# A change to a kernel

A Trainium2 kernel in raw Bass. Each change is traced through the code before it is run; then its result is given, and at the end why.

## The inputs

From the reference program:

~~~python
D_MODEL = 1024
BATCH = 1
SEQ = 512
DEPTH = 1
DEC_BATCH = 8
DEC_SEQ = 1
PAST_LEN = 2048
PAGE_SIZE = 128
N_META = 16
HA = 8
DK_A = 128
DV_A = 128
D_A = HA * DV_A
D_QKV_A = 3 * D_A
CONV_W = 4
CHUNK = 64
HB = 8
DH_B = 128
D_B = HB * DH_B
Q_BLOCK = 128
SB_SCALE = DH_B ** -0.5
D_FF = (((8 * D_MODEL + 2) // 3 + 255) // 256) * 256
D_IN = D_QKV_A + D_A + 2 * HA + 3 * D_B + 2 * D_MODEL
EPS = 1e-6
F32 = jnp.float32
kernel_name = 'hybrid_gdn_stickbreaking_decode_step'
_drawn_inputs = setup_inputs
def setup_inputs(seed: int = 0) -> dict:
    key = jax.random.key(seed)
    ks = jax.random.split(key, 24)
    n_pages = PAST_LEN // PAGE_SIZE
    n_phys = (DEC_BATCH * n_pages * 5 + 3) // 4
    def nrm(k, shape, s):
        return jax.random.normal(k, shape, F32) * s
    page_table = jax.random.permutation(ks[6], n_phys)[:DEC_BATCH * n_pages].reshape(
        DEC_BATCH, n_pages).astype(jnp.int32)
    return {
        'x_prompt': nrm(ks[0], (BATCH, SEQ, D_MODEL), 1.0),
        'x_sample': nrm(ks[1], (DEC_BATCH, DEC_SEQ, D_MODEL), 1.0),
        'cache_k': nrm(ks[2], (DEPTH, n_phys, PAGE_SIZE, HB, DH_B), 1.0),
        'cache_v': nrm(ks[3], (DEPTH, n_phys, PAGE_SIZE, HB, DH_B), 1.0),
        'state_rec': nrm(ks[4], (DEPTH, DEC_BATCH, HA, DK_A, DV_A), 0.1),
        'state_conv': nrm(ks[5], (DEPTH, DEC_BATCH, CONV_W - 1, D_QKV_A), 1.0),
        'page_table': page_table,
        'meta_tokens': nrm(ks[7], (N_META, D_MODEL), 1.0),
        'norm_mix': 1.0 + nrm(ks[8], (DEPTH, D_MODEL), 0.01),
        'w_in': nrm(ks[9], (DEPTH, D_MODEL, D_IN), D_MODEL ** -0.5),
        'conv_w': nrm(ks[10], (DEPTH, CONV_W, D_QKV_A), CONV_W ** -0.5),
        'a_log': jnp.log(jax.random.uniform(ks[11], (DEPTH, HA), F32, 1.0, 16.0)),
        'dt_bias': -4.0 + nrm(ks[12], (DEPTH, HA), 0.5),
        'gdn_norm': 1.0 + nrm(ks[13], (DEPTH, DV_A), 0.01),
        'sb_bias': -6.0 + nrm(ks[21], (DEPTH, HB), 0.5),
        'w_pa': nrm(ks[14], (DEPTH, D_A, D_MODEL), D_A ** -0.5),
        'w_pb': nrm(ks[15], (DEPTH, D_B, D_MODEL), D_B ** -0.5),
        'w_o': nrm(ks[16], (DEPTH, D_MODEL, D_MODEL), D_MODEL ** -0.5),
        'norm_ffn': 1.0 + nrm(ks[17], (DEPTH, D_MODEL), 0.01),
        'w_ffn_in': nrm(ks[18], (DEPTH, D_MODEL, 2 * D_FF), D_MODEL ** -0.5),
        'w_ffn_out': nrm(ks[19], (DEPTH, D_FF, D_MODEL), D_FF ** -0.5),
        'norm_final': 1.0 + nrm(ks[20], (D_MODEL,), 0.01),
    }
def setup_inputs(seed=0):
    import zlib
    import numpy as np
    out = dict(_drawn_inputs(seed))
    spreads = {}
    factors = {'norm_mix': 3.907, 'gdn_norm': 8.0, 'sb_bias': 8.0, 'norm_ffn': 8.0, 'norm_final': 5.915}
    for name, (base, spread) in spreads.items():
        noise = np.random.default_rng([zlib.crc32(name.encode()), seed]).standard_normal(out[name].shape)
        drawn = base * np.exp(spread * noise) if base else spread * noise
        out[name] = __import__('jax').numpy.asarray(drawn.astype(out[name].dtype))
    for name, factor in factors.items():
        out[name] = (out[name] * factor).astype(out[name].dtype)
    return out
~~~

## The kernel

This version passes the check below. Parts that the changes do not touch are left out, as marked.

~~~python
from contextlib import ExitStack
import concourse.bass as bass
from concourse import mybir
F32 = mybir.dt.float32
F32R = mybir.dt.float32r
I32 = mybir.dt.int32
ALU = mybir.AluOpType
ACT = mybir.ActivationFunctionType
AX = mybir.AxisListType
P = 128
D = 1024
KT = D // P
META, SEQ, DB = 16, 512, 8
LP = META + SEQ
TOKENS = LP + DB
HALF = TOKENS // 2
KEPT = TOKENS - META
TT = 5
LAST = TOKENS - 4 * P
LASTP = LP - 4 * P
H = 8
PAGES, PAGE = 16, 128
CW = 4
# ... lines 24 to 27 left out
NQKV = 24
# ... lines 29 to 59 left out
READ_COUNT = []
# ... lines 61 to 74 left out
def sb_at(kt, q):
    for k, a, b, bank, col in SB_PIECES:
        if k == kt and a <= q < b:
            return bank, col + q - a, SB_FLAT[bank] + col + q - a
# ... lines 79 to 88 left out
for (_s, _q), _pages in K_PAGES.items():
# ... lines 90 to 92 left out
    elif _s != "att":
        _half, _t = (len(_pages) + 1) // 2, max(KT * 2, KT * _s + 2 * _q - 1)
        K_ISSUE[_t // KT, _t % KT] = K_ISSUE.get((_t // KT, _t % KT), []) + _pages[:_half]
        K_ISSUE[_s, 2 * _q] = K_ISSUE.get((_s, 2 * _q), []) + _pages[_half:]
CONV_ORDER = [*range(H, 2 * H), *range(0, H), *range(2 * H, 3 * H)]
INVERT_AT = {(4, 0): range(0, 9), (4, 1): range(9, 20), (4, 2): range(20, 31)}
# ... lines 99 to 109 stand in the diff
QUAD_TILES += [i for i in range(8 * 6, 8 * 8 + 7) if i not in (8 * 6 + 3, 8 * 7 + 3)]
QUAD_AT = {t: n for n, t in enumerate(QUAD_TILES)}
N_HALF = 2 * V_EARLY * QUADS
# ... lines 113 to 123 left out
for _n in range(N_QUAD):
# ... lines 125 to 127 left out
    elif _n == FIRST_LATE:
# ... lines 129 to 136 left out
def build(nc, io):
    with ExitStack() as ctx:
        def sb(name, shape, dt=F32):
            return ctx.enter_context(nc.sbuf_tensor(name, shape, dt))
# ... lines 141 to 144 left out
        def sem(name):
            return ctx.enter_context(nc.semaphore(name))
# ... lines 147 to 160 left out
        dsuf = sb("dsuf", [P, 2, P])
# ... lines 162 to 165 left out
        tri_le = sb("tri_le", [P, P])
# ... lines 167 to 171 left out
        convw = sb("convw", [P, CW, NQKV])
# ... lines 173 to 179 left out
        R, R2 = twins("R", [P, 21056])
# ... lines 181 to 207 left out
        cT = at(0, NQKV, TOKENS)
        oaT = at(0, H, TOKENS)
        G0 = 3 * A8
        upad = at(G0, 2, 3 + TOKENS)
# ... lines 212 to 220 left out
        PA, X, XT, xtmp = vring[:, 0, :], vring[:, 1, :], vring[:, 0, :], at(G0 + 7 * 1024, 1024)
        PA4, X4 = lsmall[0:H, 128:384], lsmall[0:H, 384:640]
        ksq = lsmall[:, 128:256]
        krs, bvs = [slot(0), slot(1)], [in_heads(kring, 0), in_heads(kring, 1)]
        Lm = {32: in_heads(kring, 2), 64: in_heads(kring, 3)}
        gm, QL, DC, O, osq = slot(6), slot(7), [in_heads(qbc, 0), slot(2)], in_heads(qbc, 1), slot(3)
        vnb, S = in_heads(vacc, 0), in_heads(vacc, 1)
# ... lines 228 to 288 left out
        act_read = sem("act_read")
# ... lines 290 to 305 left out
        cv_first = sem("cv_first")
        up_zero, cv_step, cs_done, raw_c = sem("up_zero"), sem("cv_step"), sem("cs_done"), sem("raw_c")
# ... lines 308 to 311 left out
        gm_ok, dr_mm, dr_ex, dr_ok = sem("gm_ok"), sem("dr_mm"), sem("dr_ex"), sem("dr_ok")
# ... lines 313 to 321 left out
        g_pe, g_act, g_dve, g_pool = (sem(n) for n in ("g_pe", "g_act", "g_dve", "g_pool"))
# ... lines 323 to 334 left out
        def wait_read(eng, t):
            eng.wait_ge(act_read if reader(t) == "act" else dve_read, READ_COUNT[t])
# ... lines 337 to 343 left out
        def split_hi(act, t):
            for p in range(piece_of(t), done(t)):
                n = (pieces[p][3] - pieces[p][2]) * P
                act.wait_ge(w_in_slot[p % RING], slot_value(p))
                nc.scalar.activation(fr(whi[:, p % RING, 0:n]), wring[:, p % RING, 0:n], ACT.Copy).then_inc(w_hi, 1)
# ... lines 349 to 354 left out
        def act_hi(act, i, dst, src):
            if i < 2 * KT:
                act.wait_ge(a_full, i + 1)
            else:
                act.wait_ge(dve_read, READ_COUNT[T_FI + 2 * (i - 2 * KT) + 1])
            nc.scalar.activation(fr(kept(dst)), kept(src), ACT.Copy).then_inc(a_hi, 1)
# ... lines 361 to 377 left out
        def chunk(c):
            return LASTP if c == 4 else P
        LEVELS = {c: (32, 64) if c < 4 else () for c in range(TT)}
# ... lines 381 to 383 left out
        def both(c, *names):
            return [(c,) + (n if isinstance(n, tuple) else (n,)) + (g,) for n in names for g in G2]
        def levels_pe(c):
            return both(c, "kq") + [k for s in LEVELS[c] for k in both(c, ("q1", s), ("up", s))]
        def levels_32(c):
# ... lines 389 to 397 stand in the diff
            more = d < TT
            pe_keys += (both(c, "ks") if c else []) + (both(d, "tk") if more else []) + (both(c, "qs") if c else [])
            pe_keys += (both(d, "tv") if more else []) + both(c, "vn") + (both(d, "dc") if more else [])
            pe_keys += both(c, "kv", "o2") + (levels_pe(d) if more else []) + both(c, "ot")
            act_keys += (both(c, "qs") if c else []) + both(c, "vn") + (both(d, "dc") if more else [])
            act_keys += [(c, "rt")]
            act_keys += [k for s in LEVELS[d] for k in both(d, ("q1", s))] if more else []
            act_keys += both(c, "ot")
            dve_keys += (both(c, "R") if c else []) + (both(d, "kr", "bv") if more else []) + both(c, "S", "o")
            dve_keys += both(d, "qk") if more else []
            dve_keys += [(c, "ss"), (c, "ms"), (c, "rc"), (c, "rq"), (c, "on")]
            dve_keys += levels_32(d) + levels_64(d) if more else []
            pool_keys += both(d, *[("L", s) for s in LEVELS[d]], "cm") if more else []
            pool_keys += [(c + 2, "gm")] if c + 2 < TT else []
            pool_keys += [(c, "sq")]
        PE_AT, ACT_AT, DVE_AT, POOL_AT = counted(pe_keys), counted(act_keys), counted(dve_keys), counted(pool_keys)
# ... lines 414 to 417 left out
        block = ctx.enter_context(nc.Block())
        @block.sync
        def _(sp):
# ... lines 421 to 435 left out
            sp.dma_start(crow[0:CW * NQKV, :], io["conv_w"]).then_inc(par_in, 16)
# ... lines 437 to 510 left out
            def get_problems():
# ... lines 512 to 514 left out
                sp.dma_start(PA4, a4dram[:, :]).then_inc(a_in, 16)
            def put_inverse():
                sp.wait_ge(x_ok, 1)
                sp.dma_start(xdram[0][:, :], X).then_inc(x_out, 16)
                sp.wait_ge(x_ok, 2)
                sp.dma_start(xdram[1][:, :], XT).then_inc(x_out, 16)
                sp.wait_ge(x_out, 32)
            def get_inverse(c):
                sp.wait_ge(tu_zero, 2 * (c + 1))
                for blk in range(4):
                    o, r = 32 * blk, 32 * c + 8 * blk
                    for i, buf in ((0, Tm[c % 2]), (1, Um[c % 2])):
                        sp.dma_start(buf[o:o + 32, :, o:o + 32],
                                     xdram[i][r:r + 8, :].rearrange("h (i j) -> i h j", j=32)).then_inc(tu_in[c], 16)
            def last_inverse():
                sp.wait_ge(x_ok, 3)
                sp.dma_start(x4dram[:, :], PA4).then_inc(x4_out, 16)
                sp.wait_ge(x4_out, 16)
                sp.dma_start(U4[0:16, :, :], x4dram.rearrange("h (i j) -> i h j", j=16)).then_inc(u4_in, 16)
            def gdn_dma():
# ... lines 535 to 540 left out
                sp.wait_ge(g_act, ACT_AT[4, "ot", 1])
# ... lines 542 to 549 left out
            for s in range(SEGS):
                for j in range(KT):
# ... lines 552 to 573 left out
                        put_blocks(1)
                    if (s, j) == (4, 0):
                        for c in (2, 3, 4):
# ... lines 577 to 582 stand in the diff
                    for i in range(2 * H):
                        for b, p in K_PAGES["att", i]:
                            k_page(b, p)
                        if i == 0:
                            store_kv()
# ... lines 588 to 598 stand in the diff
            for p in range(T_SEG + SEGS * KT + 3, T_O):
                w_load(sp, p)
            sp.wait_ge(r_out, 16 * 5)
# ... lines 602 to 618 left out
        @block.tensor
        def _(pe):
            mm, tr = nc.tensor.matmul, nc.tensor.transpose
# ... lines 622 to 677 left out
            def cumulate(b):
# ... lines 679 to 684 left out
                mm(ps[:, 4, 0:P - H], ones[:, :], dsuf[:, 1, H:P], start=False, stop=True).then_inc(d_cum, 1)
# ... lines 686 to 789 left out
            def conv_rows():
                pe.wait_ge(raw_c, NQKV)
# ... lines 792 to 796 left out
            def decay_blocks(c):
# ... lines 798 to 801 left out
                for g in G2:
                    o = ps[0:n, 5, 64 * g:64 * g + 64] if c == 4 else ps[0:n, 6 + g, 0:4 * n]
                    mm(o, tri_le[0:n, 0:n], gms[c % 2][0:n, 4 * g:4 * g + 4, 0:n], start=True, stop=True)\
                        .then_inc(dr_mm, 1)
            def k_norm(h):
# ... lines 807 to 811 left out
                mm(ps[:, 6 + h % 2, :], ones[:, :], knorm[h % 4], start=True, stop=True).then_inc(kn_ss, 1)
            def k_norm_end():
                pe.wait_ge(kn_sq, H + 1)
                pe.wait_ge(dr_ex, 2 * TT)
                mm(ps[:, 5, 0:P], ones[:, :], ksq, start=True, stop=True).then_inc(kn_ss, 1)
# ... lines 817 to 836 left out
            def q_columns():
                pe.wait_ge(n_act, 1)
                for t in range(TT):
                    n = chunk(t)
                    m = tr(ps[0:n, 7, 8 * t:8 * t + 8], nrow[:, t * P:t * P + n], ident[64:64 + H, 64:64 + H])
                m.then_inc(n_tt, 1)
            def sampled_norm():
                pe.wait_ge(n_sq, H + 1)
                mm(ps[:, 5, 0:P], ones[:, :], qsq[1][:, 0:P], start=True, stop=True).then_inc(n_tt, 1)
# ... lines 846 to 850 left out
            def decays():
                pe.wait_ge(ab_p, 2)
                mm(ps[:, 7, 128:168], tri_le[:, :], gP, start=True, stop=True)
                mm(ps[:, 7, 192:232], tri_gt[:, :], gP, start=True, stop=True)
                mm(ps[:, 7, 256:296], ones[:, :], gP, start=True, stop=True)
                pe.wait_ge(ab_row, 32)
                mm(ps[:, 7, 384:512], ones[0:1, :], srow[0:1, :], start=True, stop=True).then_inc(ab_m, 1)
            def chunks():
                def after(eng, c, *key):
                    sm, at_ = {"act": (g_act, ACT_AT), "dve": (g_dve, DVE_AT), "pool": (g_pool, POOL_AT)}[eng]
                    pe.wait_ge(sm, at_[(c,) + key])
                def heads(g):
                    return range(4 * g, 4 * g + 4)
                def at_head(bank, c, h, w):
# ... lines 865 to 876 stand in the diff
                def decay_columns(c):
# ... lines 878 to 892 stand in the diff
                        m.then_inc(g_pe, 1)
                    if LEVELS[c]:
                        pe.wait_ge(tu_in[c], 128)
# ... lines 896 to 904 stand in the diff
                            m.then_inc(g_pe, 1)
                        w = n // 2
                        for g in G2:
                            after("act", c, "q1", s, g)
                            if s == 32:
                                after("dve", c, "qk", g)
                            else:
                                after("dve", c, "T", 32, g)
                            for h in heads(g):
                                m = mm(at_head(2 + g, c, h, w), T[0:n, h, 0:n], odd(QL[0:n, h:h + 1, 0:n], s)[:, 0],
                                       start=True, stop=True)
                            if s == 32:
                                for h in heads(g):
                                    m = mm(ps[0:n, 2 + g, 256 + (h % 4) * w:256 + (h % 4) * w + w], QL[0:n, h, 0:n],
                                           even(T[0:n, h:h + 1, 0:n], s)[:, 0], start=True, stop=True)
                            m.then_inc(g_pe, 1)
                def state_products(c, name):
                    n, t0 = chunk(c), P * c
                    block, bank = {"ks": (H, 4), "qs": (0, 6)}[name]
# ... lines 924 to 932 left out
                def new_values(c):
                    n = chunk(c)
                    U = Um[c % 2] if LEVELS[c] else U4
# ... lines 936 to 947 left out
                def updates(c):
                    n = chunk(c)
                    for g in G2:
                        after("act", c, "vn", g)
                        for h in heads(g):
                            m = mm(ps[:, 4 + g, (h % 4) * P:(h % 4) * P + P], krs[c % 2][0:n, h, :], vnb[0:n, h, :],
                                   start=True, stop=True)
                        m.then_inc(g_pe, 1)
                    for g in G2:
                        after("dve", c, "qk", g)
                        if c:
                            after("act", c, "qs", g)
                        for h in heads(g):
                            m = mm(at_head(6 + g, c, h, P), DC[c % 2][0:n, h, 0:n], vnb[0:n, h, :], start=True, stop=True)
                        m.then_inc(g_pe, 1)
                def outputs(c):
                    n = chunk(c)
                    after("dve", c, "on")
                    for g in G2:
                        for h in heads(g):
# ... lines 968 to 978 stand in the diff
                    if c:
                        state_products(c, "ks")
                    if more:
                        token_rows(c + 1, "tk")
                    if c:
                        state_products(c, "qs")
                    if more:
                        token_rows(c + 1, "tv")
                    new_values(c)
                    if more:
                        decay_columns(c + 1)
                    updates(c)
                    if more:
                        levels(c + 1)
                    outputs(c)
                pe.wait_ge(g_act, ACT_AT[4, "ot", 1])
                pe.wait_ge(g_dve, DVE_AT[4, "on"])
            def sampled_step(j):
                if j == 1:
                    pe.wait_ge(t_dve, 1)
                    pe.wait_ge(g_act, ACT_AT[4, "ot", 1])
# ... lines 1000 to 1006 left out
                    mm(ps[:, 5, 0:64], ones[:, :], dsm[:, 0, :], start=True, stop=True).then_inc(t_pe, 1)
                if j == 2:
# ... lines 1009 to 1012 left out
                    mm(ps[:, 5, 64:128], ones[:, :], dsm[:, 6, :], start=True, stop=True).then_inc(t_pe, 1)
# ... lines 1014 to 1123 left out
        def _(act):
# ... lines 1125 to 1141 left out
            def read_tile(t, dst, func=ACT.Copy, m=P):
                act.wait_ge(w_used, done(t))
                go(halves(dst[:, first_token(t):TOKENS]), pair(t, m), func).then_inc(act_read, 1)
            def softplus_part(b):
# ... lines 1146 to 1150 left out
                go(de[:, :], de[:, :], ACT.Exp, scale=-1.0).then_inc(d_exp, 1)
                act.wait_ge(d_exp, b + 1)
                go(de[:, :], de[:, :], ACT.Ln, bias=1.0).then_inc(d_ln, 1)
            def weights(b):
                act.wait_ge(d_arg, b + 1)
                go(dw[:, b, :], dz[:, b % 4, :], ACT.Exp).then_inc(d_w, 1)
# ... lines 1157 to 1161 left out
            def put_o(b):
                act.wait_ge(v_sum, b - V_EARLY + 1)
                nc.scalar.copy(obT[:, :, LP + b], ps[:, 5, 0:H]).then_inc(ob_s, 1)
# ... lines 1165 to 1168 left out
            def attend():
                def first(h):
# ... lines 1171 to 1181 left out
                    go(es, es, ACT.Exp, scale=-1.0).then_inc(s_exp, 1)
# ... lines 1183 to 1186 left out
                for h in range(H):
                    act.wait_ge(s_marg, h + 1)
                    go(zs[h % 3], zs[h % 3], ACT.Exp).then_inc(s_w, 1)
# ... lines 1190 to 1194 left out
                    nc.scalar.copy(obT[:, h, META:LP], ps[:, 6, :]).then_inc(s_o, 1)
# ... lines 1196 to 1201 left out
            def put_half(i):
                act.wait_ge(vd_s, i + 1)
                nc.scalar.copy(obT[:, 4 * (i % 2):4 * (i % 2) + 4, LP + i // 2], ps[:, 7, 0:4]).then_inc(vd_o, 1)
            def silu_conv(n):
                act.wait_ge(cv_step, (CW - 1) * (n + 1))
                y = cT[:, CONV_ORDER[n], 0:LP]
                go(y, y, ACT.Silu).then_inc(cs_done, 1)
# ... lines 1209 to 1215 stand in the diff
            def k_square(h):
                act.wait_ge(cs_done, h + 1)
                if h >= 4:
                    act.wait_ge(kn_ok, h - 3)
                go(knorm[h % 4], cT[:, H + h, 0:512], ACT.Square).then_inc(kn_sq, 1)
            def k_square_end():
                act.wait_ge(cs_done, H)
                go(ksq.rearrange("p (h t) -> p h t", h=H), cT[:, H:2 * H, 512:LP], ACT.Square).then_inc(kn_sq, 1)
# ... lines 1224 to 1227 left out
            def k_root(h):
                act.wait_ge(kn_ln, KN_SS[h])
                dst = ksq if h == H else knorm[h % 4]
                go(dst, dst, ACT.Exp, scale=-0.5).then_inc(kn_rt, 1)
            def q_square(h):
                act.wait_ge(cs_done, H + h + 1)
                if h >= 3:
                    act.wait_ge(n_ss, h - 2)
                go(qsq[h % 3], cT[:, h, 0:LP], ACT.Square).then_inc(n_sq, 1)
            def q_rows():
                act.wait_ge(n_ss, H)
                nc.scalar.copy(halves(nrow), ps[0:H, 6:8, 0:LP // 2]).then_inc(n_act, 1)
            def sampled_norm():
                act.wait_ge(sc_step, 7)
                go(cT[:, :, LP:TOKENS], cT[:, :, LP:TOKENS], ACT.Silu).then_inc(cs_done, 1)
                act.wait_ge(cs_done, NQKV + 1)
# ... lines 1244 to 1250 left out
            def decays():
                act.wait_ge(par_in, 16 * 8)
                go(eal[:, 0:H], alog[:, :], ACT.Exp).then_inc(ab_a, 1)
# ... lines 1254 to 1256 left out
                go(tmp2, tmp2, ACT.Exp, scale=-1.0).then_inc(ab_a, 1)
# ... lines 1258 to 1260 left out
            def exp_decays():
                act.wait_ge(ab_m, 1)
                go(eG, ps[:, 7, 128:168], ACT.Exp).then_inc(ab_a, 1)
                go(eR, ps[:, 7, 192:232], ACT.Exp).then_inc(ab_a, 1)
                go(eL, ps[:, 7, 256:296], ACT.Exp).then_inc(ab_a, 1)
                go(dsm[:, 8, :], ps[:, 7, 384:448], ACT.Exp).then_inc(ab_a, 1)
                nc.scalar.copy(dsm[:, 9, :], ps[:, 7, 448:512]).then_inc(ab_a, 1)
            def chunks():
                def after(eng, c, *key):
                    sm, at_ = {"pe": (g_pe, PE_AT), "dve": (g_dve, DVE_AT), "pool": (g_pool, POOL_AT)}[eng]
                    act.wait_ge(sm, at_[(c,) + key])
                def wide(bank, c, w):
                    return ps[0:chunk(c), bank, 0:4 * w].rearrange("p (h j) -> p h j", h=4)
                def decay_columns(c):
                    n = chunk(c)
                    if c == 0:
                        act.wait_ge(k_used, PAGES * DB)
                    if c == 1:
# ... lines 1279 to 1293 stand in the diff
                    if c:
                        for g in G2:
                            after("pe", c, "qs", g)
                            for h in range(4 * g, 4 * g + 4):
                                i = (h % 4) * P
                                m = go(O[0:n, h, :], ps[0:n, 6 + g, i:i + P], ACT.Copy,
                                       scale=eG[0:n, H * c + h:H * c + h + 1])
                            m.then_inc(g_act, 1)
                    for g in G2:
                        after("pe", c, "vn", g)
                        nc.scalar.copy(vnb[0:n, 4 * g:4 * g + 4, :], wide(4 + g, c, P)).then_inc(g_act, 1)
                    if c + 1 < TT:
                        decay_columns(c + 1)
                    after("dve", c, "ms")
                    go(onr[0:n, H:2 * H], onr[0:n, 0:H], ACT.Sqrt, bias=epsc[0:n, :]).then_inc(g_act, 1)
                    if c + 1 < TT:
                        levels(c + 1)
                    for g in G2:
                        after("pe", c, "ot", g)
                        go(oaT[:, 4 * g:4 * g + 4, t0:t0 + n],
                           ps[:, 6 + g, 0:4 * n].rearrange("p (h j) -> p h j", h=4), ACT.Copy,
                           scale=cols[:, 24:25]).then_inc(g_act, 1)
            def sampled_root():
                act.wait_ge(t_pe, 4)
                go(dsm[:, 7, :], ps[:, 5, 64:128], ACT.Identity, scale=1.0 / P, bias=epsc[:, :]).then_inc(t_act, 1)
                act.wait_ge(t_act, 1)
                go(dsm[:, 7, :], dsm[:, 7, :], ACT.Sqrt).then_inc(t_act, 1)
            def sampled_out():
                act.wait_ge(t_dve, T_ON)
                go(oaT[:, :, LP:TOKENS].rearrange("p h b -> p b h"),
                   dsm[:, 5, :].rearrange("p (b h) -> p b h", h=H), ACT.Copy, scale=cols[:, 24:25]).then_inc(t_act, 1)
# ... lines 1325 to 1332 left out
            read_tile(T_AB, abT[:, :], m=2 * H)
            for n in range(KT):
                read_tile(T_Q + n, qbT[:, n, :])
            decays()
            for s in range(SEGS):
                for j in range(KT):
# ... lines 1339 to 1341 left out
                    if (s, j) in SOFT_AT:
                        softplus_part(SOFT_AT[s, j])
                    if (s, j) in WEIGHT_AT:
                        weights(WEIGHT_AT[s, j])
                    if s in (0, 1):
                        read_tile(t, (kbT, vbT)[s][:, j, :])
                    elif s in (2, 3, 4):
# ... lines 1349 to 1373 stand in the diff
                        if n in (11, 12):
                            k_log(2 * n - 18)
# ... lines 1376 to 1379 left out
                            for h in range(4):
                                k_root(h)
# ... lines 1382 to 1387 stand in the diff
                        if n == 22:
                            q_rows()
                    elif s == 5:
# ... lines 1391 to 1393 left out
                        go(halves(kept(ztmp[:, j % 2, :])), pair(t), ACT.Silu).then_inc(act_read, 1)
                    elif s in (6, 8):
                        read_tile(t, (sgA if s == 6 else sgB)[:, j, :], ACT.Sigmoid)
# ... lines 1397 to 1430 left out
            for n in range(FT + 1):
                if n < FT:
                    if n >= 2:
                        act.wait_ge(dve_read, READ_COUNT[T_FI + 2 * (n - 2) + 1])
# ... lines 1435 to 1448 left out
        def _(dve):
# ... lines 1450 to 1545 left out
            def conv(n):
                k = CONV_ORDER[n]
                y = cT[:, k, 0:LP]
                dve.wait_ge(cv_first, n + 1)
                for i in range(1, CW):
                    u, w = upad[:, n % 2, i:i + LP], convw[:, i, k:k + 1]
                    if i > 1:
                        dve.wait_ge(cv_step, (CW - 1) * n + i - 1)
                    v.scalar_tensor_tensor(y, u, w, y, ALU.mult, ALU.add).then_inc(cv_step, 1)
            def conv_sampled():
                y = cT[:, :, LP:TOKENS]
                dve.wait_ge(raw_c, NQKV)
                def w(i):
                    return per_head(convw[:, i, :], DB)
                v.tensor_tensor(y, rawt[:, :, 3:11], w(CW - 1), ALU.mult).then_inc(sc_step, 1)
                cb = cbuf[:, :, :].rearrange("p n (b i) -> p n b i", i=3)
                for i in range(3):
                    dve.wait_ge(sc_step, 1 + 2 * i)
                    v.tensor_tensor(cvt, cb[:, :, :, i], w(i), ALU.mult).then_inc(sc_step, 1)
                    dve.wait_ge(sc_step, 2 + 2 * i)
                    v.tensor_tensor(y, y, cvt, ALU.add).then_inc(sc_step, 1)
# ... lines 1567 to 1577 left out
            def eliminate(a, x, tmp, n, steps, base):
                p = a.shape[0]
                A3, X3, T3 = (b.rearrange("p (i j) -> p i j", j=n) for b in (a, x, tmp))
                for j in steps:
                    lo, w = n - 1 - j, j + 1
                    if base + 2 * j:
                        dve.wait_ge(x_st, base + 2 * j)
                    v.tensor_tensor(T3[:, 0:lo, 0:w], A3[:, j + 1:n, j:j + 1].to_broadcast([p, lo, w]),
                                    X3[:, j:j + 1, 0:w].to_broadcast([p, lo, w]), ALU.mult).then_inc(x_st, 1)
                    dve.wait_ge(x_st, base + 2 * j + 1)
                    v.tensor_tensor(X3[:, j + 1:n, 0:w], X3[:, j + 1:n, 0:w], T3[:, 0:lo, 0:w], ALU.subtract)\
                        .then_inc(x_st, 1)
            def invert(steps):
# ... lines 1591 to 1593 left out
                eliminate(PA, X, xtmp, 32, steps, 0)
                if steps[-1] == 30:
                    dve.wait_ge(x_st, 62)
# ... lines 1597 to 1603 stand in the diff
            def q_columns():
                dve.wait_ge(n_tt, 1)
                dve.wait_ge(n_dve, 1)
                v.tensor_copy(nr_q[:, 0:32], ps[:, 7, 0:32]).then_inc(n_dve, 1)
                v.tensor_copy(nr_q[0:LASTP, 32:40], ps[0:LASTP, 7, 32:40]).then_inc(n_dve, 1)
            def norms():
# ... lines 1610 to 1615 left out
                v.scalar_tensor_tensor(cT[:, 0:H, LP:TOKENS], cT[:, 0:H, LP:TOKENS], SCALE, rs8[:, 0:H, :],
                                       ALU.mult, ALU.mult).then_inc(n_dve, 1)
                v.tensor_tensor(cT[:, H:2 * H, LP:TOKENS], cT[:, H:2 * H, LP:TOKENS], rs8[:, H:2 * H, :], ALU.mult)\
# ... lines 1619 to 1641 left out
            def chunks():
                def after(eng, c, *key):
                    sm, at_ = {"act": (g_act, ACT_AT), "pe": (g_pe, PE_AT), "pool": (g_pool, POOL_AT),
                               "dve": (g_dve, DVE_AT)}[eng]
                    dve.wait_ge(sm, at_[(c,) + key])
                def hs(g):
                    return slice(4 * g, 4 * g + 4)
                def wide(bank, c, w):
                    return ps[0:chunk(c), bank, 0:4 * w].rearrange("p (h j) -> p h j", h=4)
                def token_rows(c):
# ... lines 1652 to 1659 stand in the diff
                                        per_head(bt[0:n, H * c + 4 * g:H * c + 4 * g + 4], P), ALU.mult).then_inc(g_dve, 1)
                def query_products(c):
                    n = chunk(c)
                    for g in G2:
                        after("pe", c, "kq", g)
                        after("pool", c, "cm", g)
                        d = DC[c % 2][0:n, hs(g), 0:n]
                        v.tensor_tensor(d, wide(2 + g, c, n), d, ALU.mult).then_inc(g_dve, 1)
                def levels(c):
                    n, w = chunk(c), chunk(c) // 2
                    T, U = Tm[c % 2], Um[c % 2]
                    def product(g, s, o):
                        return ps[0:n, 2 + g, o:o + 4 * w].rearrange("p (h b s) -> p h b s", h=4, s=s)
                    if not LEVELS[c]:
                        return
                    for g in G2:
                        after("pe", c, "up", 32, g)
                        ue, te = odd(U[:, hs(g), :], 32), even(T[:, hs(g), :], 32)
                        v.tensor_tensor(ue, ue, product(g, 32, 0), ALU.subtract).then_inc(g_dve, 1)
                        v.tensor_tensor(te, te, product(g, 32, 256), ALU.subtract).then_inc(g_dve, 1)
                    for g in G2:
                        after("pe", c, "up", 64, g)
# ... lines 1682 to 1692 stand in the diff
                    if c:
                        for g in G2:
                            after("pe", c, "ks", g)
                            for h in range(4 * g, 4 * g + 4):
                                i = (h % 4) * P
                                b = bvs[c % 2][0:n, h, :]
                                m = v.scalar_tensor_tensor(b, ps[0:n, 4 + g, i:i + P], nbG[0:n, H * c + h:H * c + h + 1],
                                                           b, ALU.mult, ALU.add)
# ... lines 1701 to 1706 stand in the diff
                            for h in range(4 * g, 4 * g + 4):
                                i = (h % 4) * P
                                m = v.scalar_tensor_tensor(S[:, h, :], S[:, h, :], eL[:, H * c + h:H * c + h + 1],
                                                           ps[:, 4 + g, i:i + P], ALU.mult, ALU.add)
                        else:
                            m = v.tensor_copy(S[:, hs(g), :], wide(4 + g, c, P))
                        m.then_inc(g_dve, 1)
                    for g in G2:
                        after("pe", c, "o2", g)
                        if c:
                            after("act", c, "qs", g)
                            m = v.tensor_tensor(O[0:n, hs(g), :], O[0:n, hs(g), :], wide(6 + g, c, P), ALU.add)
                        else:
                            m = v.tensor_copy(O[:, hs(g), :], wide(6 + g, c, P))
# ... lines 1721 to 1737 left out
            def sampled_delta():
# ... lines 1739 to 1747 left out
                qk, kk, t1, vn, t2, o, osq, rs, eg, be = (dsm[:, i, :] for i in range(10))
# ... lines 1749 to 1780 left out
            v.tensor_copy(convw[:, :, :], ps[:, 6, P:P + 96].rearrange("p (i n) -> p i n", i=CW)).then_inc(par_c, 1)
# ... lines 1782 to 1795 left out
            for s in range(SEGS):
# ... lines 1797 to 1799 left out
                if s == 2:
                    dve.wait_ge(qd_out, 16)
                    v.memset(nr_q, 0.0).then_inc(n_dve, 1)
                    v.memset(upad[:, :, 0:CW - 1], 0.0).then_inc(up_zero, 1)
                for q in range(4):
# ... lines 1805 to 1814 left out
                    if s == 7:
                        for j in (2 * q, 2 * q + 1):
                            dve.wait_ge(act_read, READ_COUNT[T_SEG + 6 * KT + j])
# ... lines 1818 to 1830 left out
                    if (s, q) in ARG_AT:
                        chain_arg(ARG_AT[s, q])
# ... lines 1833 to 1838 left out
                    dve.wait_ge(s_av, H)
                    dve.wait_ge(v_out, 16 * 6)
# ... lines 1841 to 1847 stand in the diff
                        v.tensor_copy(convrow_sb[0:11, i, :], ps[0:11, (0, 1, 2, 3, 6, 7)[i], :])\
                            .then_inc(co_c, 1)
                    sampled_delta()
            for n in range(KT):
                dve.wait_ge(act_read, READ_COUNT[T_SEG + 8 * KT + n])
# ... lines 1853 to 1855 left out
                dve.wait_ge(dve_read, READ_COUNT[T_PB + n])
# ... lines 1857 to 1871 left out
            dve.wait_ge(dve_read, READ_COUNT[T_O + KT - 1])
            normalise(1, hT, KT, rstd1)
            for n in range(FT + 1):
# ... lines 1875 to 1880 left out
                if n < FT:
                    dve.wait_ge(act_read, READ_COUNT[T_FI + 2 * n])
# ... lines 1883 to 1892 left out
            dve.wait_ge(dve_read, READ_COUNT[T_FO + KT - 1])
# ... lines 1894 to 1897 left out
        def _(pool):
# ... lines 1899 to 1911 left out
            keep(tri_le[:, :], tri_le[:, :], [[1, P]], 0, -1).then_inc(const_ready, 1)
# ... lines 1913 to 1968 left out
            for n in range(NQKV):
                pool.wait_ge(act_read, READ_COUNT[T_SEG + 2 * KT + n])
                g_.tensor_copy(rawt[:, CONV_ORDER[n], :], upad[:, n % 2, CW - 1 + LP - 3:CW - 1 + TOKENS])\
                    .then_inc(raw_c, 1)
# ... lines 1973 to 1979 left out
                if 3 <= n <= 5:
                    pool.wait_ge(dr_mm, 2 * (n - 2))
# ... lines 1982 to 1995 left out
            def after(eng, c, *key):
                sm, at_ = {"act": (g_act, ACT_AT), "pe": (g_pe, PE_AT), "dve": (g_dve, DVE_AT),
                           "pool": (g_pool, POOL_AT)}[eng]
                pool.wait_ge(sm, at_[(c,) + key])
            def levels(c):
                for s in LEVELS[c]:
                    for g in G2:
                        if c:
                            after("pe", c - 1, "q1", s, g)
                        g_.tensor_tensor(Lm[s][:, 4 * g:4 * g + 4, :], DR[c][:, 4 * g:4 * g + 4, :],
                                         lvl[:, 5 + s // 64, :].unsqueeze(1).to_broadcast([P, 4, P]), ALU.mult)\
                            .then_inc(g_pool, 1)
            def decay_columns(c):
                n = chunk(c)
                for g in G2:
                    after("act", c, "dc", g)
                    d = DC[c % 2][0:n, 4 * g:4 * g + 4, 0:n]
                    keep(d, d, [[0, 4], [1, n]], 0, -1).then_inc(g_pool, 1)
            pool.wait_ge(a_ok, TT)
            pool.wait_ge(k_used, PAGES * DB)
            decay_rows(0, gm).then_inc(g_pool, 1)
# ... lines 2017 to 2021 left out
            decay_rows(1, gm).then_inc(g_pool, 1)
            for c in range(TT):
# ... lines 2024 to 2027 left out
                if c + 2 < TT:
                    after("pe", c + 1, "dc", 1)
                    decay_rows(c + 2, gm).then_inc(g_pool, 1)
# ... lines 2031 to 2046 left out
            for j in range(KT):
                pool.wait_ge(act_read, READ_COUNT[T_SEG + 5 * KT + j])
                g_.tensor_copy(zsv[:, j, :], ztmp[:, j % 2, LP:TOKENS]).then_inc(zs_cp, 1)
                g_.tensor_tensor(oaT[:, j, META:LP], oaT[:, j, META:LP], ztmp[:, j % 2, META:LP], ALU.mult).then_inc(z_done, 1)
# ... lines 2051 to 2056 left out
            g_.tensor_tensor(oaT[:, :, LP:TOKENS], oaT[:, :, LP:TOKENS], zsv[:, :, :], ALU.mult).then_inc(zs_done, 1)
# ... lines 2058 to 2091 left out
~~~

## The check

Each version is built for the chip and then run in the instruction-level simulator with its race detector on. The run must end, and the outputs must be finite and agree with the reference within bounds. A version can fail by a data race, a semaphore race, a deadlock, NaN or inf, wrong values, a read of memory that it has not written, or a refusal by the build. The simulator fills memory that was never written with NaN and refuses most reads of bytes that still belong to an earlier tile.

## Change 1, to the kernel above

~~~diff
--- before.py
+++ after.py
@@ -99,11 +99,11 @@
 KN_SS = {**{h: h + 1 for h in range(H)}, H: H + 1}
 def conv_at(u):
     return T_SEG + 2 * KT + u
-SOFT_AT = {(0, 5): 0, (1, 4): 1, (2, 0): 2, (2, 3): 3, (2, 7): 4, (4, 4): 5, (6, 0): 6, (6, 4): 7}
-SUMS_AT = {(0, 6): 0, (1, 5): 1, (2, 0): 2, (2, 5): 3, (3, 1): 4, (4, 7): 5, (6, 0): 6, (6, 5): 7}
-WEIGHT_AT = {(1, 1): 0, (1, 7): 1, (2, 1): 2, (2, 7): 3, (3, 3): 4, (5, 1): 5, (6, 1): 6, (6, 6): 7}
-SP_AT = {(0, 3): 0, (1, 2): 1, (2, 0): 2, (2, 2): 3, (3, 0): 4, (4, 3): 5, (6, 0): 6, (6, 2): 7}
-ARG_AT = {(1, 0): 0, (1, 3): 1, (2, 0): 2, (2, 3): 3, (3, 1): 4, (4, 3): 5, (6, 0): 6, (6, 2): 7}
+SOFT_AT = {(0, 5): 0, (1, 4): 1, (2, 0): 2, (2, 3): 3, (2, 7): 4, (6, 0): 5, (6, 4): 6, (8, 0): 7}
+SUMS_AT = {(0, 6): 0, (1, 5): 1, (2, 0): 2, (2, 5): 3, (3, 1): 4, (6, 0): 5, (6, 5): 6, (8, 0): 7}
+WEIGHT_AT = {(1, 1): 0, (1, 7): 1, (2, 1): 2, (2, 7): 3, (3, 3): 4, (6, 1): 5, (6, 6): 6, (8, 1): 7}
+SP_AT = {(0, 3): 0, (1, 2): 1, (2, 0): 2, (2, 2): 3, (3, 0): 4, (6, 0): 5, (6, 2): 6, (8, 0): 7}
+ARG_AT = {(1, 0): 0, (1, 3): 1, (2, 0): 2, (2, 3): 3, (3, 1): 4, (6, 0): 5, (6, 2): 6, (8, 0): 7}
 QUADS = 4
 V_EARLY = 2
 QUAD_TILES = [8 * 5 + 2, 8 * 5 + 4, 8 * 5 + 6]
@@ -389,9 +389,9 @@
             return [(c, n, 32, g) for g in G2 for n in ("U", "T")] if LEVELS[c] else []
         def levels_64(c):
             return both(c, ("U", 64)) if LEVELS[c] else []
-        pe_keys = both(0, "tk", "tv", "dc") + levels_pe(0)
+        pe_keys = both(0, "tk", "dc") + levels_pe(0) + both(0, "tv")
         act_keys = both(0, "dc") + both(0, *[("q1", s) for s in LEVELS[0]])
-        dve_keys = both(0, "kr", "bv", "qk") + levels_32(0) + levels_64(0)
+        dve_keys = both(0, "kr", "qk") + levels_32(0) + levels_64(0) + both(0, "bv")
         pool_keys = [(0, "gm")] + both(0, ("L", 32), ("L", 64), "cm") + [(1, "gm")]
         for c in range(TT):
             d = c + 1
@@ -577,6 +577,9 @@
                             put_blocks(c)
                     if (s, j) == (4, 1):
                         get_problems()
+                    if (s, j) == (4, 6):
+                        put_inverse()
+                        get_inverse(0)
                 if s == 1:
                     v_half(0)
                     v_half(1)
@@ -588,11 +591,9 @@
                         if i + 2 < 2 * H:
                             v_half(i + 2)
                 if s == 4:
-                    put_inverse()
-                    get_inverse(0)
                     get_inverse(1)
+                    get_inverse(2)
                     last_inverse()
-                    get_inverse(2)
                     get_inverse(3)
                 if s == 4:
                     gdn_dma()
@@ -865,12 +866,12 @@
                     return ps[0:chunk(c), bank, (h % 4) * w:(h % 4) * w + w]
                 def token_rows(c, name):
                     n, t0 = chunk(c), P * c
-                    block, bank = {"tk": (H, 0), "tv": (2 * H, 2)}[name]
+                    block, bank = {"tk": (H, 0 if c else 4), "tv": (2 * H, 2)}[name]
                     for g in G2:
-                        if c and name == "tk":
+                        if name == "tv":
+                            after("dve", max(c - 1, 0), "U", 64, g)
+                        elif c:
                             after("act", c - 1, "q1", 64, g)
-                        elif c:
-                            after("dve", c - 1, "U", 64, g)
                         for h in heads(g):
                             m = tr(at_head(bank + g, c, h, P), cT[:, block + h, t0:t0 + n], ident[:, :])
                         m.then_inc(g_pe, 1)
@@ -878,15 +879,18 @@
                     n = chunk(c)
                     after("pool", c, "gm")
                     for g in G2:
-                        after("dve", c, "kr", g)
+                        if c:
+                            after("dve", c, "kr", g)
                         for h in heads(g):
-                            m = mm(at_head(g, c, h, n), gm[0:n, h, 0:n], tri_le[0:n, 0:n], start=True, stop=True)
+                            m = mm(at_head(g if c else 6 + g, c, h, n), gm[0:n, h, 0:n], tri_le[0:n, 0:n],
+                                   start=True, stop=True)
                         m.then_inc(g_pe, 1)
                 def levels(c):
                     n, t0 = chunk(c), P * c
                     T, U = Tm[c % 2], Um[c % 2]
                     for g in G2:
-                        after("dve", c, "bv", g)
+                        if c:
+                            after("dve", c, "bv", g)
                         for h in heads(g):
                             m = mm(at_head(2 + g, c, h, n), cT[:, H + h, t0:t0 + n], cT[:, h, t0:t0 + n],
                                    start=True, stop=True)
@@ -896,9 +900,9 @@
                     for s in LEVELS[c]:
                         for g in G2:
                             after("pool", c, "L", s, g)
-                            if s == 32:
+                            if s == 32 and c:
                                 after("act", c, "dc", g)
-                            else:
+                            elif s == 64:
                                 after("dve", c, "U", 32, g)
                             for h in heads(g):
                                 m = mm(at_head(g, c, h, n), Lm[s][0:n, h, 0:n], U[0:n, h, 0:n], start=True, stop=True)
@@ -968,11 +972,13 @@
                             m = tr(ps[:, 6 + g, (h % 4) * n:(h % 4) * n + n], O[0:n, h, :], ident[0:n, 0:n])
                         m.then_inc(g_pe, 1)
                 token_rows(0, "tk")
+                decay_columns(0)
+                levels(0)
                 pe.wait_ge(cs_done, NQKV)
                 token_rows(0, "tv")
-                decay_columns(0)
+                after("act", 0, "dc", 1)
                 q_columns()
-                levels(0)
+                after("dve", 0, "kr", 1)
                 sampled_norm()
                 for c in range(TT):
                     more = c + 1 < TT
@@ -1209,7 +1215,7 @@
             def decay_blocks(c):
                 n = chunk(c)
                 for g in G2:
-                    act.wait_ge(dr_mm, 2 * c + g + 1)
+                    act.wait_ge(dr_mm, 2 * TT if c == 4 else 2 * c + g + 1)
                     src = ps[0:n, 5, 64 * g:64 * g + 64] if c == 4 else ps[0:n, 6 + g, 0:4 * n]
                     go(DR[c][0:n, 4 * g:4 * g + 4, 0:n], src.rearrange("p (h j) -> p h j", h=4), ACT.Exp)\
                         .then_inc(dr_ex, 1)
@@ -1279,15 +1285,15 @@
                         after("pool", 0, "L", 64, 1)
                     for g in G2:
                         after("pe", c, "dc", g)
-                        go(DC[c % 2][0:n, 4 * g:4 * g + 4, 0:n], wide(g, c, n), ACT.Exp).then_inc(g_act, 1)
+                        go(DC[c % 2][0:n, 4 * g:4 * g + 4, 0:n], wide(g if c else 6 + g, c, n), ACT.Exp).then_inc(g_act, 1)
                 def levels(c):
                     for s in LEVELS[c]:
                         for g in G2:
                             after("pe", c, "q1", s, g)
                             nc.scalar.copy(QL[:, 4 * g:4 * g + 4, :], wide(g, c, P)).then_inc(g_act, 1)
                 decay_columns(0)
+                levels(0)
                 sampled_norm()
-                levels(0)
                 norm_roots()
                 for c in range(TT):
                     n, t0 = chunk(c), P * c
@@ -1349,25 +1355,10 @@
                         if n == 0:
                             act.wait_ge(v_out, 16 * 6)
                             act.wait_ge(up_zero, 1)
-                        if n >= 2:
-                            act.wait_ge(cv_step, (CW - 1) * (n - 1))
-                            act.wait_ge(raw_c, n - 1)
-                        read_tile(t, upad[:, n % 2, CW - 1:CW - 1 + TOKENS])
-                        act.wait_ge(act_read, READ_COUNT[t])
-                        k = CONV_ORDER[n]
-                        go(cT[:, k, 0:LP], upad[:, n % 2, 0:LP], ACT.Copy, scale=convw[:, 0, k:k + 1]).then_inc(cv_first, 1)
-                        if n % 2 and n >= 3:
-                            silu_conv(n - 3)
-                            silu_conv(n - 2)
                         if 3 <= n <= 6:
                             decay_blocks(n - 3)
                         if n == 6:
                             decay_blocks(4)
-                        if n in (5, 9):
-                            for h in range(n - 5, n - 1):
-                                k_square(h)
-                        if n == 9:
-                            k_square_end()
                         if n in (7, 8):
                             k_log(2 * n - 14)
                             k_log(2 * n - 13)
@@ -1382,6 +1373,21 @@
                         if n == 12:
                             for h in range(4, H + 1):
                                 k_root(h)
+                        if n >= 2:
+                            act.wait_ge(cv_step, (CW - 1) * (n - 1))
+                            act.wait_ge(raw_c, n - 1)
+                        read_tile(t, upad[:, n % 2, CW - 1:CW - 1 + TOKENS])
+                        act.wait_ge(act_read, READ_COUNT[t])
+                        k = CONV_ORDER[n]
+                        go(cT[:, k, 0:LP], upad[:, n % 2, 0:LP], ACT.Copy, scale=convw[:, 0, k:k + 1]).then_inc(cv_first, 1)
+                        if n % 2 and n >= 3:
+                            silu_conv(n - 3)
+                            silu_conv(n - 2)
+                        if n in (5, 9):
+                            for h in range(n - 5, n - 1):
+                                k_square(h)
+                        if n == 9:
+                            k_square_end()
                         if 17 <= n <= 20:
                             q_square(2 * n - 34)
                             q_square(2 * n - 33)
@@ -1597,7 +1603,7 @@
                     v.tensor_copy(XT.rearrange("p (j i) -> p j i", i=32), X.rearrange("p (i j) -> p j i", j=32))\
                         .then_inc(x_ok, 2)
             def invert_last():
-                eliminate(PA4, X4, xtmp[0:H, 0:256], 16, range(15), 62)
+                eliminate(PA4, X4, dsuf[0:H, :, :].rearrange("p a n -> p (a n)"), 16, range(15), 62)
                 dve.wait_ge(x_st, 62 + 30)
                 v.tensor_copy(PA4.rearrange("p (j i) -> p j i", i=16), X4.rearrange("p (i j) -> p j i", j=16))\
                     .then_inc(x_ok, 1)
@@ -1652,8 +1658,10 @@
                     n = chunk(c)
                     for g in G2:
                         after("pe", c, "tk", g)
-                        v.tensor_tensor(krs[c % 2][0:n, hs(g), :], wide(g, c, P),
+                        v.tensor_tensor(krs[c % 2][0:n, hs(g), :], wide(g if c else 4 + g, c, P),
                                         per_head(eR[0:n, H * c + 4 * g:H * c + 4 * g + 4], P), ALU.mult).then_inc(g_dve, 1)
+                def value_rows(c):
+                    n = chunk(c)
                     for g in G2:
                         after("pe", c, "tv", g)
                         v.tensor_tensor(bvs[c % 2][0:n, hs(g), :], wide(2 + g, c, P),
@@ -1682,11 +1690,13 @@
                         ue = odd(U[:, hs(g), :], 64)
                         v.tensor_tensor(ue, ue, product(g, 64, 0), ALU.subtract).then_inc(g_dve, 1)
                 dve.wait_ge(raw_c, NQKV)
+                dve.wait_ge(cv_step, (CW - 1) * NQKV)
                 token_rows(0)
                 query_products(0)
+                levels(0)
+                value_rows(0)
+                q_columns()
                 conv_sampled()
-                q_columns()
-                levels(0)
                 norms()
                 for c in range(TT):
                     n = chunk(c)
@@ -1701,6 +1711,9 @@
                             m.then_inc(g_dve, 1)
                     if c + 1 < TT:
                         token_rows(c + 1)
+                        value_rows(c + 1)
+                    if c == 1:
+                        invert_last()
                     for g in G2:
                         after("pe", c, "kv", g)
                         if c:
@@ -1841,7 +1854,6 @@
                 if s == 4:
                     conv(NQKV - 2)
                     conv(NQKV - 1)
-                    invert_last()
                     chunks()
                     for i in range(6):
                         dve.wait_ge(co_t, i + 1)
~~~

### Trace

1. Hunks in order.
 - Tables: the sampled-attention stages of blocks 5, 6, 7 go to (6,0..), (6,2..6), (8,0..1).
 - Key lists: chunk 0 becomes tk, dc, levels, tv on PE and kr, qk, levels, bv on DVE.
 - SP: `put_inverse`/`get_inverse(0)` move to (4,6); `get_inverse(2)` precedes `last_inverse`.
 - PE: tk(0) goes to banks 4/5 and dc(0) to banks 6/7; some c=0 waits go; tv waits on U 64.
 - ACT: `decay_blocks(4)` waits `2 * TT`; dc(0) is read from 6+g; `levels(0)` precedes `sampled_norm`; decay and k-norm work precedes each tile read.
 - DVE: the scratch for `invert_last` becomes `dsuf`, and the call moves to c==1; `value_rows` is split out; `conv_sampled` moves after `q_columns`.

2. Key counts. PE runs tk, dc, kq, q1/up for 32, q1/up for 64, then tv. The list is `both(0,"tk","dc") + levels_pe(0) + both(0,"tv")`, which agrees. DVE runs kr0, kr1, qk0, qk1, U/T 32 per g, U 64 per g, bv0, bv1, which agrees. For later chunks `token_rows(c+1)` then `value_rows(c+1)` gives kr0 kr1 bv0 bv1, as `both(d,"kr","bv")` does. ACT runs dc then q1 for 32 and 64, which agrees. `invert_last` increments only `x_st` and `x_ok`, so no g_dve value shifts.

3. Does dc(0) overwrite banks 6/7 while `q_rows` reads `ps[0:H, 6:8, ...]`? `q_columns`, with its n_act wait, now comes later. The gate is `after("pool", c, "gm")`. Pool issues gm(0) only after its loop over NQKV, whose last trip waits `act_read` for tile n=23. ACT issues `q_rows` at n=22, before `read_tile` of 23. The Trainium skill's PSUM page calls the ScalarE queue strict FIFO, so the increment of tile 23 follows the copy. Closed.

4. Are banks 2/3 and 0/1 free for kq(0) and q1(0)? The removed bv wait leaves kq(0) behind the same gm gate, hence after the read of tile 23. q1 also waits `tu_in[0]`. kq reads cT for q and k. At n=21 ACT runs silu for 18 and 19, before the read of 23, so silu of entries 0..15 is complete. k scaling was already needed by tk, which was first before; its wait is in left-out lines.

5. Banks 4/5 for tk(0). In the printed lines bank 5 last held k_norm_end's sum, read by ACT by about n=12. PE's q norms depend on `n_sq`, issued from n=17, which orders that read. In the printed lines bank 4 last held `cumulate(4)` at (3,1), read by DVE's argument stage; `weights(4)` waits d_arg and runs at (3,3). With block 5 gone from segment 4, nothing printed there writes bank 4. ACT's later increments, which PE waits on, cover it.

6. krs[0] is slot(0). If slots start at G0, it overlays `upad`. Old DVE order ran after its convolutions; now `dve.wait_ge(cv_step, 72)` is explicit beside raw_c 24. ACT's first taps are covered by cv_first inside conv. That overlay is safe.

7. PE waits dropped at c=0.
 - dc(0) without kr: its banks are 6/7 and kr reads 4/5, so they are disjoint.
 - q1 32 without act dc: it writes 0/1 while dc reads 6/7, also disjoint.
 - kq without bv: tv comes after kq, and tv waits U 64.
 - q1 64 keeps U 32.
 - `q_columns` writes bank 7 after `after("act", 0, "dc", 1)`, and `sampled_norm` writes bank 5 after kr 1. Both restore what moved.

8. Does new_values(0) read bvs[0] too early? Formerly levels(0) waited bv; now bv is after U 64. PE's `sampled_norm` waits n_sq H+1. ACT raises that after `sc_step` 7, raised by DVE's `conv_sampled`, which now follows `value_rows(0)` on the FIFO DVE. So bv is complete before new_values(0), and banks 2/3 are evacuated.

9. Cycles in the prologue. DVE: kr, qk (needs kq and Pool cm, which needs ACT dc), levels(0) (needs PE up), bv (tv), q_columns (n_tt), conv_sampled. PE: tk, dc, levels, tv, q_columns, then n_sq. ACT: dc, q1, then sc_step 7. Each arrow points forward: PE q_columns needs n_act and act dc only, before the sc_step wait. No cycle.

10. SP at (4,6). put_inverse waits x_ok from invert at DVE (4,2), which finishes before the last convolutions. `get_inverse(0)` waits tu_zero 2, whose producer is left out. Could SP block loads that Pool needs? The K pages of segment 4 go out no later than (4, 2q), so at (4,6) at the latest, and weight loads run ahead (`T_SEG + SEGS * KT + 3` begins the tail). Printed lines show no cycle, but the position inside the body is left out.

11. SP later. get_inverse(2) waits tu_zero 6, then last_inverse waits x_ok 3. DVE reaches `invert_last` after value_rows(2), needing tk(2) and tv(2), hence tu_in[1], issued before. `get_inverse(3)` serves levels(3) in trip 2. Chunk 4 uses U4 only in trip 4. No circular wait.

12. invert_last on `dsuf[0:H,:,:]`: 256 columns = 16×16, same quadrant as PA4/X4. The old xtmp is `G0 + 7*1024`, presumably QL's slot(7), busy now; hence the change. Block 4 finished with dsuf by its argument stage at (3,1), and block 5 starts at (6,0), after chunks. The last scratch read is covered by `x_st` 92. PA4 and X4 lie in lsmall; ksq there was finished before get_problems. Other lsmall users during chunks are left out.

13. Block schedule. The tile list is 42, 44, 46, 48–50, 52–58, 60–70: 24 quads, four per block. Taken in block order, block 5 starts at 58 = (7,2) with weights at (6,1); block 6 at 63 with weights at (6,6); block 7 at 67 = (8,3) with weights at (8,1). dz has four slots, and pending 5, 6, 7 use 1, 2, 3, so there is no reuse. All stages at (8,0) mirror (6,0).

14. ACT reorder. At n=6, before the read of tile 6, dr_mm 10 is needed. Pool makes blocks 2..4 at n=3..5, if the waits mean that, needing at most the read of tile 5. PE can reach tile 7 with two pair buffers. k_log at n=7/8 needs squares from n=5; at 11/12, from n=9. PE's placement is left out. The `2 * TT` wait keeps PE's second group out of bank 5 during ACT's read.

15. Remaining question: ACT now writes QL before DVE's `conv_sampled`. Whether `cvt`, `rawt` or `qsq` lie in slot(7) is in left-out lines; nothing printed shows it.

16. Weighing: no certain fault was found. The riskiest new access is dc(0) into banks 6/7 against `q_rows`, closed by Pool's act_read wait ahead of gm. A race over an unseen buffer overlay or a hang from unseen PE placement would be next. The forecast is a pass.

Verdict before the run: it passes the check (chance of passing: 72 in 100).

### Result

The version passed the check. It also gave the right result on a Trainium2 chip.

## Why change 1 passed

A near version failed with a data race:

~~~text
RaceCondition: Single-core race (core 0)
WRITE(R) without proper synchronization with prior op READ(R) which is DVE instruction #2367, but this WRITE is only synchronized with DVE instructions through #2366.
Prior Instruction I-15311 : DVE TensorScalarPtr wait:S[cv_step]>=71 out=[dt.float32@R_set+12328:[[21056, 128], [1, 528]]] in=[dt.float32@R_set+13406:[[21056, 128], [1, 528]], dt.float32@convw_set+95:[[96, 128], [1, 1]], dt.float32@R_set+12328:[[21056, 128], [1, 528]]] op0=AluOpType.mult reverse0=False op1=AluOpType.add reverse1=False apply_transpose=False is_tensor_scalar_addr=False is_scalar_tensor_tensor=True is_tensor_tensor_scan=False negate_second_output=False  update:S[cv_step]++1
[cut]
~~~

From that version to this one (the hunks that bear on the fault; 5 others are left out):

~~~diff
--- before.py
+++ after.py
@@ -1655,5 +1659,5 @@
                     for g in G2:
                         after("pe", c, "tk", g)
-                        v.tensor_tensor(krs[c % 2][0:n, hs(g), :], wide(g, c, P),
+                        v.tensor_tensor(krs[c % 2][0:n, hs(g), :], wide(g if c else 4 + g, c, P),
                                         per_head(eR[0:n, H * c + 4 * g:H * c + 4 * g + 4], P), ALU.mult).then_inc(g_dve, 1)
                 def value_rows(c):
@@ -1687,9 +1691,10 @@
                         v.tensor_tensor(ue, ue, product(g, 64, 0), ALU.subtract).then_inc(g_dve, 1)
                 dve.wait_ge(raw_c, NQKV)
+                dve.wait_ge(cv_step, (CW - 1) * NQKV)
                 token_rows(0)
                 query_products(0)
-                q_columns()
                 levels(0)
                 value_rows(0)
+                q_columns()
                 conv_sampled()
                 norms()
~~~

The weak point is `token_rows(0)` on the Vector engine, the first DVE work in `chunks()` that writes `krs[0]`, which is `slot(0)`. The near version's message names the prior read as the last convolution tap: it waits `S[cv_step]>=71`, and its `u` operand starts at 13406, the third tap in `upad[:, 1]`. The later write to `R` was synchronised only through #2366, one instruction short of #2367. The message does not print the writer; it is likely the `krs` product of `token_rows(0)`.

`dve.wait_ge(cv_step, (CW - 1) * NQKV)` asks for 3 × 24 = 72, the value that tap posts on completion, and it stands just before `token_rows(0)`. `raw_c` says only that Pool has copied its columns. In the kernel before the change, `invert_last()` stood between the last `conv` and `chunks()`. Its waits on `x_st`, raised by later DVE instructions, likely carried the order past the tap. The change moves `invert_last()` to `c == 1`, so a wait is needed in its place.

The deciding rule follows from the message if the writer is that DVE product, as the added DVE wait suggests: the check does not take program order on the DVE queue as ordering this write after the read. The Vector engine skill page says of a same-engine read-after-write that the DRAIN does not make it safe; it does not treat this write-after-read.

The trace in hindsight. The forecast was right. Step 6 decided it: it asked whether `krs[0]` overlays `upad` and closed this with the wait for 72. It did not see that moving `invert_last()` had removed the earlier ordering. Step 16 named dc(0) against `q_rows` as riskiest, while the near run broke at the place of step 6.

Step 1 is false in "decay and k-norm work precedes each tile read": `k_square` and `k_square_end` stay after it; `decay_blocks`, `k_log` and `k_root` precede it.

Steps 4, 10, 12, 14 and 15 rested partly on left-out lines, and step 6 on an assumed start of the slots. The pass settles the doubts about hangs and overlays in the simulator, and the chip run gave the right result.

To carry over. When a block with waits on its own engine's semaphore is moved away from between a read and a later write of overlaid memory on that engine, check that another wait covers the completion of the last read.
